# A change to a kernel

A Trainium2 kernel in raw Bass. Each change is traced through the code before it is run; then its result is given, and at the end why.

## The inputs

From the reference program:

~~~python
D_MODEL = 1024
BATCH = 1
SEQ = 1024
DEPTH = 1
SSM_HEADDIM = 64
SSM_HEADS = 16
SSM_INNER = SSM_HEADS * SSM_HEADDIM
SSM_GROUPS = 2
SSM_HPG = SSM_HEADS // SSM_GROUPS
SSM_STATE = 64
CONV_K = 4
CHUNK = 128
CONV_DIM = SSM_INNER + 2 * SSM_GROUPS * SSM_STATE
ATT_HEADS = 8
ATT_HEADDIM = 128
ATT_INNER = ATT_HEADS * ATT_HEADDIM
Q_BLOCK = 128
N_BRANCHES = 2
EPS = 1e-6
IN_SPLITS = (SSM_INNER, CONV_DIM, SSM_HEADS, ATT_INNER, ATT_INNER, ATT_INNER, ATT_INNER, ATT_HEADS, N_BRANCHES * D_MODEL)
IN_COLS = int(sum(IN_SPLITS))
CHUNK_2 = 64
D_MIX = D_MODEL
HEAD_DIM = 64
ATT_WIDTH = 3 * D_MIX // 8
ATT_HEADS_2 = ATT_WIDTH // HEAD_DIM
ATT_PAST_CHUNKS = 8
ATT_BAND = (ATT_PAST_CHUNKS + 1) * CHUNK_2
REL_CLIP = 128
ML_WIDTH = 3 * D_MIX // 8
ML_HEADS = ML_WIDTH // HEAD_DIM
CONV_WIDTH = 4
GLA_WIDTH = D_MIX - ATT_WIDTH - ML_WIDTH
GLA_HEADS = 4
GLA_DV = GLA_WIDTH // GLA_HEADS
GLA_DK = GLA_DV // 2
GLA_KW = GLA_HEADS * GLA_DK
GLA_RANK = 16
GLA_TAU = 16.0
def setup_inputs(seed=0):
    out = dict(first_inputs(seed))
    for name, value in second_inputs(seed + 1).items():
        if name != "x":
            out[name + "_2"] = value
    return out
def setup_inputs(seed=0):
    import zlib
    import numpy as np
    out = dict(_drawn_inputs(seed))
    spreads = {}
    factors = {'b_ada': 6.868,
     'norm_w': 3.819,
     'conv_b': 8.0,
     'd_skip': 129.427,
     'ssm_norm_w': 5.922,
     'b_gate': 21.34,
     'b_alpha_2': 4.986,
     'rel_bias_2': 8.0,
     'ml_norm_g_2': 3.247}
    for name, (base, spread) in spreads.items():
        noise = np.random.default_rng([zlib.crc32(name.encode()), seed]).standard_normal(out[name].shape)
        drawn = base * np.exp(spread * noise) if base else spread * noise
        out[name] = __import__('jax').numpy.asarray(drawn.astype(out[name].dtype))
    for name, factor in factors.items():
        out[name] = (out[name] * factor).astype(out[name].dtype)
    return out
~~~

## The kernel

This version passes the check below. Parts that the changes do not touch are left out, as marked.

~~~python
from contextlib import ExitStack
import concourse.bass as bass
from concourse import mybir
F32 = mybir.dt.float32
F32R = mybir.dt.float32r
ALU = mybir.AluOpType
ACT = mybir.ActivationFunctionType
AX = mybir.AxisListType
P = 128
T = 1024
D = 1024
KT = D // P
NT = T // P
HALF = 512
# ... lines 15 to 22 left out
FOX_HEADS, FOX_D = 8, 128
# ... lines 24 to 30 left out
PAIRS = 3
HD = 64
W2 = PAIRS * P
AQ, AK, AV, AG = 0, W2, 2 * W2, 3 * W2
MQ, MK, MV, MO = 4 * W2, 5 * W2, 6 * W2, 7 * W2
# ... lines 36 to 50 left out
VEC2 = {}
def _count(table, sizes):
    at = 0
# ... lines 54 to 72 left out
N_BAND = N_GG + 2
N_ML = N_BAND + 4 * PAIRS
# ... lines 75 to 77 left out
def build(nc, io, out):
    ctx = ExitStack()
    with ctx:
        def psum(name, shape):
            return ctx.enter_context(nc.psum_tensor(name, shape, F32))
        def sem(name):
            return ctx.enter_context(nc.semaphore(name))
        def scratch(name, shape):
            return nc.dram_tensor(name, shape, F32, kind="Internal").ap()
        base = (nc.sbuf_base + 63) // 64 * 64
# ... lines 88 to 93 left out
        arena_end = nc.sbuf_usable_end
        class Region:
            def __init__(self, at, end):
                self.at, self.end = at, end
            def __call__(self, name, shape, dt=F32):
                size = 4
                for s in shape[1:]:
                    size *= s
                t = nc.alloc_sbuf_tensor_at(name, shape, dt, offset=self.at)
                self.at += (size + 31) // 32 * 32
                assert self.at <= self.end, (name, self.at, self.end)
                return t
# ... lines 106 to 120 left out
        ident = cst("ident", [P, P])
# ... lines 122 to 124 left out
        vec2 = cst("vec2", [P, NVEC2])
# ... lines 126 to 137 left out
        def row(x, i):
            return x[:, bass.ds(i, 1), :].rearrange("p a t -> p (a t)")
        def dcol(vec, table, name, i):
            return vec[:, table[name][0]:table[name][1]][:, bass.ds(i, 1)]
        acc = psum("acc", [P, 2, 2 * HALF])
        work = psum("work", [P, 4, HALF])
# ... lines 144 to 153 left out
        ml_a_scr = scratch("ml_a_scr", [8, T])
# ... lines 155 to 174 left out
        def wait_here(eng, s, value):
            eng.wait_ge(s, value)
            if eng not in ticks:
                ticks[eng] = sem(f"tick{len(ticks)}")
            eng.sem_inc(ticks[eng], 1)
        def load_w(sp, n, src, adv=0):
            if n >= 2:
                wait_here(sp, lo_done, n - 1 + 2 * adv)
            sp.dma_start(w_raw[:, n % 2, :, :], src).then_inc(w_loaded[n % 2], 16)
        def split_hi(act, n, adv=0):
            act.wait_ge(w_loaded[n % 2], 16 * (n // 2 + 1) + 16 * adv)
            if n >= 2:
                act.wait_ge(mm_done, n - 1 + 2 * adv)
            act.activation(w_hi[:, n % 2, :, :], w_raw[:, n % 2, :, :], ACT.Copy).then_inc(hi_done, 1)
        def split_lo(dve, n, adv=0):
            dve.wait_ge(hi_done, n + 1 + 2 * adv)
            dve.tensor_tensor(w_lo[:, n % 2, :, :], w_raw[:, n % 2, :, :],
                              w_hi[:, n % 2, :, :].bitcast(F32), ALU.subtract).then_inc(lo_done, 1)
        def project(pe, n, x_hi, x_lo, adv=0, after=None):
# ... lines 194 to 206 left out
        def project_part(pe, n, part, m, adv=0):
            half, kpart = divmod(part, 2)
            if part == 0:
                pe.wait_ge(lo_done, n + 1 + 2 * adv)
            if kpart == 0:
                pe.wait_ge(fill_free, 2 * m + half + 1)
            for k in range(kpart * KT // 2, (kpart + 1) * KT // 2):
                passes = [(w_hi, ha_hi), (w_hi, ha_lo), (w_lo, ha_hi)]
                for i, (w, x) in enumerate(passes):
                    mm = pe.matmul(acc[:, 0, half * HALF:(half + 1) * HALF], w[:, n % 2, k, :],
                                   x[:, k, half * HALF:(half + 1) * HALF],
                                   start=(k == 0 and i == 0), stop=(k == KT - 1 and i == 2))
            if kpart:
                mm.then_inc(mm_done if half else half_done, 1)
        def read_half(act, n, half, m, dst, adv=0):
            if half:
                projected(act, n, adv=adv)
            else:
                act.wait_ge(half_done, m + 1)
            s = slice(half * HALF, (half + 1) * HALF)
            return act.activation(dst[:, s], acc[:, 0, s], ACT.Copy).then_inc(fill_free, 1)
        def projected(eng, n, adv=0):
            eng.wait_ge(mm_done, n + 1 + 2 * adv)
        def cols(w, off, width=P):
            return w.rearrange("(k p) c -> p k c", p=P)[:, :, bass.ds(off, width)]
# ... lines 232 to 290 left out
        ar = arena()
# ... lines 292 to 560 left out
        ar = arena()
# ... lines 562 to 755 left out
            def fill(n, parts):
                for part in parts:
                    project_part(pe, n, part, n - N_Z)
# ... lines 759 to 1001 left out
        ar = Region(at_arena + 8 * T * 4, arena_end)
        root4 = ar("root4", [P, T])
        rstd4 = ar("rstd4", [P, T])
        ar = arena()
# ... lines 1006 to 1026 left out
        def act_4(act):
            begin_stage(act, 4)
            norm4.act_root(act, root4)
            def sigmoid(j, b):
                act.wait_ge(g_loaded4[b], 16 * j + 16)
                act.activation(gate4[:, b, :], gate4[:, b, :], ACT.Sigmoid,
                               bias=dcol(vec1, VEC1, "b_gate", 2 * j + b)).then_inc(g_sigmoid, 1)
# ... lines 1034 to 1078 left out
        ar = arena()
# ... lines 1080 to 1090 left out
        last = (FOX_HEADS - 1) * T * 4
# ... lines 1092 to 1097 left out
        qk_done, logits_done, diag_done, max_done = sem("qk_done"), sem("logits_done"), sem("diag_done"), sem("max_done")
        exp_done, prob_done, p_turned, p_copied = sem("exp_done"), sem("prob_done"), sem("p_turned"), sem("p_copied")
        pv_done, y_gated, za_ready = sem("pv_done"), sem("y_gated"), sem("za_ready")
# ... lines 1101 to 1105 left out
        BANK_TILES = HALF // P
        def fox_chunks(t):
            first = sum((v + BANK_TILES) // BANK_TILES for v in range(t))
# ... lines 1109 to 1125 left out
        def pool_5(pool):
# ... lines 1127 to 1129 left out
            with pool.Fori(0, FOX_HEADS) as h:
# ... lines 1131 to 1137 left out
                for t in range(NT):
                    wait_here(pool, logits_done, FC * h + fox_chunks(t)[-1][0] + 1)
                    pool.affine_select(out=prob[:, t % 2, t * P:(t + 1) * P], in_=prob[:, t % 2, t * P:(t + 1) * P],
                                       compare_op=ALU.is_ge, fill=masked_fill, base=0, pattern=[[-1, P]],
                                       channel_multiplier=1).then_inc(diag_done, 1)
            end_stage(pool, 5)
        def pe_5(pe):
# ... lines 1145 to 1149 left out
            def head(h):
                def fill(part):
                    project_part(pe, N_FOX + 4 + part // 4, part % 4, FILLS2 + 4 * h + part // 4, adv=2 * h)
                def scores(t):
                    for c, a, b in fox_chunks(t):
                        if c >= 2:
                            pe.wait_ge(logits_done, FC * h + c - 1)
                        pe.matmul(work[:, c % 2, 0:(b - a) * P], q_t[:, t * P:(t + 1) * P], k_t[:, a * P:b * P],
                                  start=True, stop=True).then_inc(qk_done, 1)
# ... lines 1159 to 1167 left out
                def weigh_values(t):
                    for c, a, b in fox_chunks(t):
                        pe.wait_ge(p_copied, FC * h + c + 1)
                        for k in range(a, b):
                            mm = pe.matmul(acc[:, 1, t * P:(t + 1) * P], v_tok[:, k, :], prob_t[:, t % 2, k, :],
                                           start=(k == 0), stop=(k == t))
                    mm.then_inc(pv_done, 1)
# ... lines 1175 to 1197 left out
        def act_5(act):
# ... lines 1199 to 1205 left out
            def head(h, last=False):
                def exps(t):
                    act.wait_ge(max_done, NT * h + t + 1)
                    w = (t + 1) * P
                    act.activation(prob[:, t % 2, 0:w], prob[:, t % 2, 0:w], ACT.Exp, bias=neg_max[:, t % 2:t % 2 + 1],
                                   accum_out=row_sum[:, t % 2:t % 2 + 1]).then_inc(exp_done, 1)
                def read_next(t):
                    i, half = divmod(t, 2)
                    read_half(act, N_FOX + 4 + i, half, FILLS2 + 4 * h + i, next_tiles[i], adv=2 * h)
                    if half:
                        act.drain().then_inc(nxt_ready, 1)
# ... lines 1217 to 1289 left out
        ar = arena()
# ... lines 1291 to 1307 left out
        def act_6(act):
            begin_stage(act, 6)
            with act.Fori(0, 4) as j:
                for b in range(2):
                    split_hi(act, N_MIX2 + b + 1, adv=j)
                    act.wait_ge(g_loaded6[b], 16 * j + 16)
                    act.activation(gate6[:, b, :], gate6[:, b, :], ACT.Sigmoid,
                                   bias=vec1[:, VEC1["b_gate"][0] + 8:VEC1["b_gate"][1]][:, bass.ds(2 * j + b, 1)]
# ... lines 1316 to 1348 left out
        ar = Region(at_arena + big, arena_end)
        xt_tile = ar("xt_tile", [P, 2, T])
        ar = arena()
# ... lines 1352 to 1378 left out
        def act_7(act):
# ... lines 1380 to 1395 left out
            for i, (root, bank, eps) in enumerate(((root89, 2, eps2_col), (root8, 0, eps_col))):
                act.wait_ge(norm7.summed, norm7.tiles + i + 1)
                act.activation(root[:, :], work[:, bank:bank + 2, :], ACT.Sqrt, bias=eps[:, :],
                               scale=1.0 / D).then_inc(norm7.rooted, 1)
            end_stage(act, 7)
        def dve_7(dve):
# ... lines 1402 to 1405 left out
            with dve.Fori(0, 4) as j:
                for b in range(2):
# ... lines 1408 to 1411 left out
                    dve.scalar_tensor_tensor(row(res, 2 * j + b), acc[:, n % 2, :], ada[:, 16:24][:, bass.ds(2 * j + b, 1)],
                                             xt_tile[:, b, :], ALU.mult, ALU.add).then_inc(acc_free[n % 2], 1)
                    dve.drain().then_inc(res_done, 1)
                    dve.wait_ge(norm7.squared, norm7.tiles + 2 * j + b + 1)
                    dve.tensor_tensor(sums7[:, :, :], sums7[:, :, :], sq7[:, :, :], ALU.add).then_inc(squares_added, 1)
# ... lines 1417 to 1422 left out
        def pool_7(pool):
            begin_stage(pool, 7)
            with pool.Fori(0, 4) as j:
                for b in range(2):
                    wait_here(pool, res_done, 2 * j + b + 1)
                    pool.dma_start(xt_tile[:, b, :], row(xt_scr, 2 * j + b)).then_inc(xt_loaded[b], 16)
            end_stage(pool, 7)
        ar = Region(at_rest8, arena_end)
# ... lines 1431 to 1433 left out
        def sp_8(sp):
            wait_here(sp, lo_done, N_SMALL2 - 1)
            sp.dma_start(w_raw[:, N_SMALL2 % 2, :, 0:32], cols(w_in2f, MI, 32)).then_inc(w_loaded[N_SMALL2 % 2], 16)
            sp.dma_start(w_raw[:, N_SMALL2 % 2, :, 32:64], cols(w_in2f, MF, 32)).then_inc(w_part, 16)
            sp.dma_start(w_raw[:, N_SMALL2 % 2, :, 64:P], cols(w_in2f, GA, 64)).then_inc(w_part, 16)
# ... lines 1439 to 1441 left out
        w_in2f = w_in2.rearrange("a d c -> (a d) c")
# ... lines 1443 to 1453 left out
        def dve_8(dve):
# ... lines 1455 to 1462 left out
            for f in range(KT):
# ... lines 1464 to 1466 left out
                dve.tensor_tensor(ha_lo[:, f, :], h2_tile[:, f % 2, :], ha_hi[:, f, :].bitcast(F32),
                                  ALU.subtract).then_inc(x_lo_done, 1)
# ... lines 1469 to 1475 left out
        keep = Region(at_arena + (NCHUNK * (1 + CHUNK) * 4 + 31) // 32 * 32, arena_end)
        B_tok = keep("B_tok", [P, NT, 8])
        em_tok = keep("em_tok", [P, NT, 8])
        PAD = 3
        nxt = keep("nxt", [P, 4, T + 8])
        nxt_t = nxt[:, :, PAD:PAD + T]
        at_arena2 = keep.at
        y2 = Region(at_ya + big, at_ya + 2 * big)("y2", [P, KT, T])
        ar = Region(at_arena2, arena_end)
# ... lines 1485 to 1489 left out
        ar = Region(at_ya, at_ya + big)
        spm = {k: ar(f"spm_{k}", [32, T]) for k in ("u", "e", "relu", "s", "s2", "p")}
        ga_t = Region(ar.at, at_ya + big)("ga_t", [P, T])
        ig9 = ar("ig9", [32, T])
# ... lines 1494 to 1502 stand in the diff
            for j in range(2):
                load_w(sp, N_GG + j, cols(w_in2f, GG + P * j))
        def act_9(act):
            begin_stage(act, 9)
            def silu_gate(n, i):
                if n > N_MG + 1:
                    split_hi(act, n + 1)
                projected(act, n)
                act.activation(y2[:, i, :], acc[:, n % 2, :], ACT.Silu).then_inc(acc_free[n % 2], 1)
# ... lines 1512 to 1518 stand in the diff
            split_hi(act, N_MG + 2)
            softplus_al.act(act, spa["u"][:, :], spa["e"][:, :], spa["relu"][:, :])
# ... lines 1521 to 1531 stand in the diff
            for i in range(4):
                n = N_BAND + i
                split_hi(act, n + 1)
                projected(act, n)
                act.activation(nxt_t[:, i, :], acc[:, n % 2, :], ACT.Copy).then_inc(acc_free[n % 2], 1)
            act.drain().then_inc(nxt_ready, 4)
            end_stage(act, 9)
# ... lines 1539 to 1572 stand in the diff
            softplus_ml.dve_series(dve, *(spm[k][:, :] for k in ("relu", "s", "s2", "p")))
            dve.drain()
            lf = spm["e"]
# ... lines 1576 to 1587 stand in the diff
            split_lo(dve, N_BAND)
            dve.drain()
            la = spa["u"]
            dve.tensor_scalar(la[:, :], spa["p"][:, :], -1.0 / GLA_TAU, None, ALU.mult)
            dve.drain()
            for c in range(NCHUNK):
                dve.tensor_tensor_scan(b_gla[:, c, 1:1 + CHUNK], la[:, c * CHUNK:(c + 1) * CHUNK],
                                       zero_col[:, :].to_broadcast([P, CHUNK]), 0.0, ALU.add, ALU.add)
            for i in range(4):
# ... lines 1597 to 1603 stand in the diff
            pool.memset(b_gla[:, :, 0:1], 0.0)
            pool.memset(nxt[:, :, 0:PAD], 0.0)
            with pool.Fori(0, ML_HEADS) as h:
                pool.dma_start(bias_rows[:, P - 1:3 * P - 1],
                               rel_rev[bass.ds(h, 1), 0:2 * P].rearrange("a r -> (a r)").partition_broadcast(P)
                               ).then_inc(bias_moved, 16)
                wait_here(pool, bias_moved, 64 * h + 16)
                pool.tensor_copy(bias_rows[:, 0:P - 1], bias_rows[:, P - 1:P].to_broadcast([P, P - 1]))
                pool.tensor_copy(bias_rows[:, 3 * P - 1:3 * P], bias_rows[:, P - 1:P])
                pool.tensor_copy(bias_tile[:, 0:3 * P], bias_rows[:, P - 1:P].to_broadcast([P, 3 * P]))
# ... lines 1614 to 1620 left out
                pool.memset(bias_tile[0:HD, BANDW - HD:BANDW], MASKED)
                pool.memset(bias_tile[HD:P, 0:HD], MASKED)
                pool.drain()
# ... lines 1624 to 1632 stand in the diff
        ar = Region(at_arena2, arena_end)
        bq = ar("bq", [P, T])
        bk = ar("bk", [P, T])
# ... lines 1636 to 1639 left out
        ar = Region(at_ya, at_ya + big)
# ... lines 1641 to 1643 left out
        att_tok = ar("att_tok", [P, 2 * NT, HD])
        BU = 2 * NT
# ... lines 1646 to 1651 left out
        HD_SCALE = float(HD) ** -0.5
        def band_tiles(u):
            return min(u // 2, BAND_TILES - 1) + 1
        def band_chunks(u):
            first = sum(1 if band_tiles(v) <= 4 else 2 for v in range(u))
            n = band_tiles(u)
            return [(first, 0, n)] if n <= 4 else [(first, 0, 3), (first + 1, 3, n)]
        def pair_chunks(m):
            first = band_chunks(2 * m)[0][0]
# ... lines 1661 to 1676 left out
        def pe_10(pe):
            begin_stage(pe, 10)
            with pe.Fori(0, PAIRS) as p:
                def fill(q):
                    project_part(pe, N_BAND + 4 + q // 4, q % 4, FILLS + 4 * p + q // 4, adv=2 * p)
                def scores(m, i):
                    k0 = m + 1 - band_tiles(2 * m)
                    for c, u, a, b in pair_chunks(m)[i]:
                        r = u % 2
                        if c >= 2:
                            pe.wait_ge(logits_done, C5 + BC * p + c // 2 * 2)
                        pe.matmul(work[:, r, 0:(b - a) * P], bq[r * HD:(r + 1) * HD, m * P:(m + 1) * P],
                                  bk[r * HD:(r + 1) * HD, (k0 + a) * P:(k0 + b) * P], start=True, stop=True).then_inc(qk_done, 1)
                def turn_probs(u):
                    pe.wait_ge(exp_done, U5 + BU * p + u + 1)
# ... lines 1692 to 1698 left out
                def weigh_values(u):
                    m, r = divmod(u, 2)
                    n = band_tiles(u)
                    for c, a, b in band_chunks(u):
                        pe.wait_ge(p_copied, C5 + BC * p + c + 1)
                        for t in range(a, b):
                            mm = pe.matmul(acc[:, 1, u * HD:(u + 1) * HD], band_pt[:, u % 2, t, :],
                                           bv_tok[:, m + 1 - n + t, r * HD:(r + 1) * HD], start=(t == 0), stop=(t == n - 1))
                    mm.then_inc(pv_done, 1)
# ... lines 1708 to 1733 left out
        def act_10(act):
            begin_stage(act, 10)
            with act.Fori(0, PAIRS) as p:
                def exps(u):
                    act.wait_ge(max_done, U5 + BU * p + u + 1)
                    w = band_tiles(u) * P
                    act.activation(band_p[:, u % 4, 0:w], band_p[:, u % 4, 0:w], ACT.Exp, bias=band_max[:, u:u + 1],
                                   accum_out=band_sum[:, u:u + 1]).then_inc(exp_done, 1)
                def read_next(h):
                    i, half = divmod(h, 2)
                    read_half(act, N_BAND + 4 + i, half, FILLS + 4 * p + i, nxt_t[:, i, :], adv=2 * p)
# ... lines 1745 to 1761 left out
        def dve_10(dve):
            begin_stage(dve, 10)
            dve.drain().then_inc(band_gated, 1)
            with dve.Fori(0, PAIRS) as p:
# ... lines 1766 to 1770 left out
                for m in range(NT):
                    w = band_tiles(2 * m) * P
                    for chunks in pair_chunks(m):
                        for c, u, a, b in chunks:
                            if m >= 2 and a == 0:
                                dve.wait_ge(p_turned, C5 + BC * p + band_chunks(u - 3)[0][0])
                            dve.wait_ge(qk_done, C5 + BC * p + c + 1)
                            dve.scalar_tensor_tensor(band_p[:, u % 4, a * P:b * P], work[:, u % 2, 0:(b - a) * P], HD_SCALE,
                                                     band_bias[:, u % 2, BANDW - w + a * P:BANDW - w + b * P],
                                                     ALU.mult, ALU.add).then_inc(logits_done, 1)
# ... lines 1781 to 1784 left out
                    if m % 2 == 1:
                        split_lo(dve, N_BAND + 5 + m // 2, adv=2 * p)
                dve.wait_ge(pv_done, U5 + BU * p + BU)
                dve.reciprocal(band_inv[:, :], band_sum[:, :])
                dve.drain()
                dve.tensor_tensor(att_tok[:, :, :], acc[:, 1, :].rearrange("p (u d) -> p u d", d=HD),
                                  band_inv[:, :].unsqueeze(2).to_broadcast([P, BU, HD]), ALU.mult).then_inc(tok_done, 1)
                dve.wait_ge(feat_turned, p + 1)
                dve.tensor_tensor(row(y2, p), work[:, 2:4, :].rearrange("p a b -> p (a b)"), row(y2, p), ALU.mult)
# ... lines 1794 to 1800 stand in the diff
        mv_tok = ar("mv_tok", [P, 2 * NT, HD + 1])
        den = ar("den", [P, 2 * NT])
# ... lines 1803 to 1916 stand in the diff
                for b in range(NT):
                    mm = pe.transpose(acc[:, 1, b * P:(b + 1) * P], h_tok[:, 2 * b:2 * b + 2, :], ident[:, :])
                mm.then_inc(feat_turned, 1)
# ... lines 1920 to 1962 stand in the diff
                act.drain().then_inc(acc_free[a], 4 * PAIRS)
# ... lines 1964 to 2002 stand in the diff
                dve.tensor_reduce(ss11[:, :], h_sq[:, :, :], AX.X, ALU.add).then_inc(ss_ready, 1)
                dve.wait_ge(root_ready, p + 1)
                dve.reciprocal(den[:, :], root11[:, :])
# ... lines 2006 to 2013 stand in the diff
            end_stage(dve, 11)
        ar = Region(at_arena2, arena_end)
        gq_t = ar("gq_t", [P, T])
# ... lines 2017 to 2057 left out
        N_TAIL = N_OUT2 + KT
# ... lines 2059 to 2066 left out
        def early(x, n):
            return x[:, n % 2, 0:K_EARLY, :]
        def load_early(sp, f):
            n = N_OUT2 + f
            wait_here(sp, lo_done, n - 1)
            sp.dma_start(early(w_raw, n), cols(w_out2, f * P)[:, 0:K_EARLY, :]).then_inc(w_loaded[n % 2], 16)
# ... lines 2073 to 2108 left out
        def pe_12(pe):
            begin_stage(pe, 12)
            pe.wait_ge(nxt_ready, NXT_READY)
            for c in range(NCHUNK):
                for i in range(2):
                    at = c * 2 + i
# ... lines 2115 to 2130 left out
            def turn_keys(c):
# ... lines 2132 to 2135 left out
                pe.transpose(work[:, 3, 0:P], k_dec[:, b, :], ident[:, :]).then_inc(kdec_turned, 1)
# ... lines 2137 to 2354 left out
        late = Region(at_ha + 2 * T * 4, at_ha + big)
# ... lines 2356 to 2375 left out
        def pe_13(pe):
            def finish(t, h, f):
# ... lines 2378 to 2383 left out
                for k in range(2):
                    if t == 0:
                        pe.wait_ge(x_lo_done, LO_SPLITS[13] + K_EARLY + k + 1)
                    n, at = (N_TAIL + j) % 2, k * (KT // 2) + i
# ... lines 2388 to 2437 left out
        def _(sp):
# ... lines 2439 to 2453 left out
        def _(act):
# ... lines 2455 to 2469 left out
        def _(pe):
# ... lines 2471 to 2520 left out
def kernel(**inputs):
# ... lines 2522 to 2527 left out
    io = {name: nc.dram_tensor(f"in_{name}", a.shape, F32, kind="ExternalInput").ap() for name, a in arrays.items()}
# ... lines 2529 to 2532 left out
~~~

## The check

Each version is built for the chip and then run in the instruction-level simulator with its race detector on. The run must end, and the outputs must be finite and agree with the reference within bounds. A version can fail by a data race, a semaphore race, a deadlock, NaN or inf, wrong values, a read of memory that it has not written, or a refusal by the build. The simulator fills memory that was never written with NaN and refuses most reads of bytes that still belong to an earlier tile.

## Change 1, to the kernel above

~~~diff
--- before.py
+++ after.py
@@ -1494,9 +1494,10 @@
         f9 = ar("f9", [32, T])
         m9, em9 = spm["relu"], spm["s2"]
         softplus_ml, softplus_al = Softplus(1), Softplus(2)
-        gates_read, alpha_mul, m_ready, em_ready = sem("gates_read"), sem("alpha_mul"), sem("m_ready"), sem("em_ready")
-        ab_ready, turned9 = sem("ab_ready"), sem("turned9")
-        rstd8_ready = sem("rstd8_ready")
+        gates_act, gates_pe, gates_dve = sem("gates_act"), sem("gates_pe"), sem("gates_dve")
+        GATES_READ, EM_READY = 1, 2
+        ALPHA_MUL, GATES_TURNED = 1, 2
+        M_READY, AB_READY, RSTD8_READY = 1, 2, 3
         def sp_9(sp):
             for j in range(1, PAIRS):
                 load_w(sp, N_MG + j, cols(w_in2f, MG + P * j))
@@ -1512,7 +1513,7 @@
             act.wait_ge(res_saved, 16)
             act.activation(ig9[:, :], acc[0:32, N_SMALL2 % 2, :], ACT.Identity, bias=gate_bias2[0:32, :])
             act.activation(ga_t[64:64 + GLA_RANK, :], acc[64:64 + GLA_RANK, N_SMALL2 % 2, :], ACT.Copy)
-            act.drain().then_inc(gates_read, 1)
+            act.drain().then_inc(gates_act, 1)
             split_hi(act, N_MG + 1)
             softplus_ml.act(act, spm["u"][:, :], spm["e"][:, :], spm["relu"][:, :])
             silu_gate(N_MG, 3)
@@ -1521,11 +1522,11 @@
             for j in range(1, PAIRS):
                 silu_gate(N_MG + j, 3 + j)
             split_hi(act, N_GG + 1)
-            act.wait_ge(m_ready, 1)
-            act.activation(em9[:, :], m9[:, :], ACT.Exp, scale=-1.0).then_inc(em_ready, 1)
+            act.wait_ge(gates_dve, M_READY)
+            act.activation(em9[:, :], m9[:, :], ACT.Exp, scale=-1.0).then_inc(gates_act, 1)
             projected(act, N_GG)
             act.activation(y2[:, 6, :], acc[:, N_GG % 2, :], ACT.Silu).then_inc(acc_free[N_GG % 2], 1)
-            act.wait_ge(turned9, 1)
+            act.wait_ge(gates_pe, GATES_TURNED)
             for dst, bank in ((B_tok, 2), (em_tok, 3)):
                 act.activation(dst[:, :, :], work[:, bank, 0:NT * 32].rearrange("p (t h) -> p t h", h=32)[:, :, 0:8], ACT.Copy)
             silu_gate(N_GG + 1, 7)
@@ -1539,34 +1540,34 @@
         def pe_9(pe):
             begin_stage(pe, 9)
             project(pe, N_MG, ha_hi, ha_lo)
-            pe.wait_ge(gates_read, 1)
+            pe.wait_ge(gates_act, GATES_READ)
             for h in range(2):
                 mm = pe.matmul(work[:, h, :], w_alpha[64:64 + GLA_RANK, :],
                                ga_t[64:64 + GLA_RANK, h * HALF:(h + 1) * HALF], start=True, stop=True)
-            mm.then_inc(alpha_mul, 1)
+            mm.then_inc(gates_pe, 1)
             for j in range(1, PAIRS):
                 project(pe, N_MG + j, ha_hi, ha_lo)
             project(pe, N_GG, ha_hi, ha_lo)
-            pe.wait_ge(ab_ready, 1)
-            pe.wait_ge(em_ready, 1)
+            pe.wait_ge(gates_dve, AB_READY)
+            pe.wait_ge(gates_act, EM_READY)
             for src, bank in ((spm["u"], 2), (em9, 3)):
                 for i in range(NT):
                     mm = pe.transpose(work[:, bank, i * 32:(i + 1) * 32], src[:, i * P:(i + 1) * P], ident[0:32, 0:32])
-            mm.then_inc(turned9, 1)
+            mm.then_inc(gates_pe, 1)
             project(pe, N_GG + 1, ha_hi, ha_lo)
             for i in range(4):
                 project(pe, N_BAND + i, ha_hi, ha_lo)
             end_stage(pe, 9)
         def dve_9(dve):
             begin_stage(dve, 9)
-            dve.wait_ge(gates_read, 1)
+            dve.wait_ge(gates_act, GATES_READ)
             dve.tensor_scalar(spm["u"][:, :], acc[32:64, N_SMALL2 % 2, :], gate_bias2[32:64, :], -1.0, ALU.add,
                               ALU.mult).then_inc(acc_free[N_SMALL2 % 2], 1)
             dve.drain().then_inc(softplus_ml.ready, 1)
             split_lo(dve, N_MG + 1)
             softplus_ml.dve_ratio(dve, *(spm[k][:, :] for k in ("e", "s", "s2")))
             split_lo(dve, N_MG + 2)
-            dve.wait_ge(alpha_mul, 1)
+            dve.wait_ge(gates_pe, ALPHA_MUL)
             dve.tensor_scalar(spa["u"][:, :], work[:, 0:2, :].rearrange("p a b -> p (a b)"),
                               vec2[:, VEC2["b_alpha_2"][0]:VEC2["b_alpha_2"][1]], -1.0, ALU.add, ALU.mult)
             dve.drain().then_inc(softplus_al.ready, 1)
@@ -1576,12 +1577,12 @@
             dve.tensor_scalar(lf[:, :], spm["p"][:, :], -1.0, None, ALU.mult)
             dve.drain()
             dve.tensor_tensor_scan(f9[:, :], lf[:, :], zero_col[0:32, :].to_broadcast([32, T]), 0.0, ALU.add, ALU.add)
-            dve.tensor_tensor_scan(m9[:, :], lf[:, :], ig9[:, :], 0.0, ALU.add, ALU.max).then_inc(m_ready, 1)
+            dve.tensor_tensor_scan(m9[:, :], lf[:, :], ig9[:, :], 0.0, ALU.add, ALU.max).then_inc(gates_dve, 1)
             dve.drain()
             split_lo(dve, N_GG)
             dve.tensor_tensor(spm["u"][:, :], ig9[:, :], f9[:, :], ALU.subtract)
             dve.tensor_tensor(spm["s"][:, :], f9[:, :], m9[:, :], ALU.subtract)
-            dve.drain().then_inc(ab_ready, 1)
+            dve.drain().then_inc(gates_dve, 1)
             softplus_al.dve_ratio(dve, *(spa[k][:, :] for k in ("e", "s", "s2")))
             split_lo(dve, N_GG + 1)
             softplus_al.dve_series(dve, *(spa[k][:, :] for k in ("relu", "s", "s2", "p")))
@@ -1597,7 +1598,7 @@
                 split_lo(dve, N_BAND + i + 1)
                 if i == 1:
                     dve.reciprocal(root8[:, :], root8[:, :])
-                    dve.drain().then_inc(rstd8_ready, 1)
+                    dve.drain().then_inc(gates_dve, 1)
             end_stage(dve, 9)
         def pool_9(pool):
             begin_stage(pool, 9)
@@ -1624,9 +1625,9 @@
                 pool.dma_start(bias_scr[bass.ds(h, 1), :, :].rearrange("a q w -> q (a w)"), bias_tile[:, :]
                                ).then_inc(bias_moved, 16)
                 wait_here(pool, bias_moved, 64 * h + 64)
-            pool.wait_ge(rstd8_ready, 1)
+            pool.wait_ge(gates_dve, RSTD8_READY)
             pool.dma_start(root8_scr, root8[:, :]).then_inc(sums_saved, 16)
-            pool.wait_ge(ab_ready, 1)
+            pool.wait_ge(gates_dve, AB_READY)
             pool.dma_start(ml_a_scr, spm["s"][0:8, :]).then_inc(sums_saved, 16)
             pool.wait_ge(sums_saved, 64)
             end_stage(pool, 9)
@@ -1794,7 +1795,6 @@
                 dve.drain().then_inc(band_gated, 1)
             end_stage(dve, 10)
         ar = Region(at_arena2, arena_end)
-        at_conv = ar.at
         ml_conv = ar("ml_conv", [P, 2, T])
         mq_t = ar("mq_t", [P, T])
         mk_t = ar("mk_t", [P, T])
@@ -1803,114 +1803,115 @@
         den_abs = ar("den_abs", [P, 2 * NT])
         ss11 = ar("ss11", [P, 2 * NT])
         root11 = ar("root11", [P, 2 * NT])
+        w_key = ar("w_key", [P, NT, 2])
+        ml_decay = ar("ml_decay", [P, NT])
+        ml_state = ar("ml_state", [P, NT - 1, HD + 1])
         ar = Region(at_ya, at_ya + big)
-        BLOCKS = NT * (NT + 1) // 2
-        at_pt = ar.at
-        ml_pt = ar("ml_pt", [P, BLOCKS, P])
-        h_sq = Region(at_pt, ar.at)("h_sq", [P, 2 * NT, HD])
-        at_so = ar.at
+        ml_pt = ar("ml_pt", [P, 2, NT, P])
         so = ar("so", [P, T])
         h_tok = ar("h_tok", [P, 2 * NT, HD])
-        rows_ya = ar
-        ar = Region(at_arena2 + 20 * T + 512, arena_end)
+        mk_tok = ar("mk_tok", [P, 2 * NT, HD])
+        h_sq = ar("h_sq", [P, 2 * NT, HD])
         a_bc = ar("a_bc", [P, 2, T])
-        rows_conv, rows_so = Region(at_conv, at_conv + 2 * T * 4), Region(at_so, at_so + T * 4)
-        row1_at = [rows_ya, rows_conv, rows_conv, rows_so, rows_ya, rows_conv, ar, ar]
-        ml_pt1 = [place(f"ml_pt1_{jb}", [P, NT - jb, P]) for jb, place in enumerate(row1_at)]
-        ROW_IN_SO = row1_at.index(rows_so)
+        q_in = Region(at_arena2 + 20 * T + 3072, arena_end)("q_in", [P, T])
+        a_end = a_bc[:, :, P - 1::P]
         abc_loaded, ml_gated = sem("abc_loaded"), sem("ml_gated")
-        ml_conved, mqk_ready, so_ready = sem("ml_conved"), sem("mqk_ready"), sem("so_ready")
+        ml_conved, mqk_ready = sem("ml_conved"), sem("mqk_ready")
         d_done, pt_done, pt_masked = sem("d_done"), sem("pt_done"), sem("pt_masked")
+        ml_args, ml_gates = sem("ml_args"), sem("ml_gates")
+        OUT_GATE, EXPONENTIALS = 1, 2
+        key_steps, state_steps = sem("key_steps"), sem("state_steps")
+        KEYS_TURNED, STATES_MADE = 1, 2
+        KEYS_WEIGHED, STATES_CHAINED = 1, 3
         V10, U10, C10, FILLS10 = V5 + PAIRS, U5 + PAIRS * BU, C5 + PAIRS * BC, FILLS + PAIRS * 4
         ss_ready, root_ready = sem("ss_ready"), sem("root_ready")
         SLOTS = HALF // (HD + 1)
         out_banks = [acc[:, 1, 0:HALF], acc[:, 1, HALF:2 * HALF], work[:, 2, :]]
-        START_FILLS = 5
-        MID_FILLS = {0: (2, 2), 1: (1, 1), 2: (1, 0), 3: (1, 0)}
-        LAST_FILLS = 16 - START_FILLS - sum(a + b for a, b in MID_FILLS.values())
-        def pt_row(r, jb):
-            if r:
-                return ml_pt1[jb][:, :, :].rearrange("p a b -> p (a b)")
-            at = jb * NT - jb * (jb - 1) // 2
-            return ml_pt[:, at:at + NT - jb, :].rearrange("p a b -> p (a b)")
-        def ml_chunks(jb):
-            widths = [(NT - v) * P for v in range(jb + 1)]
-            first = 2 * sum((w + HALF - 1) // HALF for w in widths[:-1])
-            return [[(first + 2 * i + r, r, a, min(a + HALF, widths[-1])) for r in range(2)]
-                    for i, a in enumerate(range(0, widths[-1], HALF))]
-        MC = 2 * sum(((NT - jb) * P + HALF - 1) // HALF for jb in range(NT))
+        ROUND = HALF // P
+        LAST_FILLS = 7
         def slot_groups():
             for g in range(0, 2 * NT, SLOTS):
                 n = min(SLOTS, 2 * NT - g)
                 yield slice(g, g + n), n, out_banks[g // SLOTS][:, 0:n * (HD + 1)].rearrange("p (u e) -> p u e", e=HD + 1)
+        def pair_half(r):
+            return slice(r * HD, (r + 1) * HD)
         def sp_11(sp):
-            for i, off in enumerate((MQ, MK, MV, MO)):
-                load_w(sp, N_ML + i, cols(w_in2f, off))
-            with sp.Fori(0, PAIRS - 1) as p:
+            for p in range(PAIRS):
                 for i, off in enumerate((MQ, MK, MV, MO)):
-                    load_w(sp, N_ML + 4 + i, cols(w_in2f, off + P + P * p), adv=2 * p)
+                    load_w(sp, N_ML + 4 * p + i, cols(w_in2f, off + P * p))
         def pool_11(pool):
             begin_stage(pool, 11)
             pool.memset(mv_tok[:, :, HD:HD + 1], 1.0)
             zero_fill = pool.to_reg(0.0)
-            with pool.Fori(0, PAIRS) as p:
-                wait_here(pool, ml_gated, p + 1)
+            for p in range(PAIRS):
+                if p:
+                    pool.wait_ge(d_done, BU * p)
+                    pool.wait_ge(ml_args, p)
                 for r in range(2):
-                    pool.dma_start(a_bc[:, r, :], ml_a_scr[bass.ds(2 * p + r, 1), :].rearrange("a t -> (a t)").partition_broadcast(P)
+                    pool.dma_start(a_bc[:, r, :], ml_a_scr[2 * p + r:2 * p + r + 1, :].rearrange("a t -> (a t)").partition_broadcast(P)
                                    ).then_inc(abc_loaded, 16)
-                wait_here(pool, so_ready, p + 1)
-                pool.tensor_tensor(row(y2, 3 + p), row(y2, 3 + p), so[:, :], ALU.mult)
-                for u in range(BU):
-                    wait_here(pool, pt_done, MC * p + ml_chunks(u // 2)[0][u % 2][0] + 1)
-                    diag = pt_row(u % 2, u // 2)[:, 0:P]
-                    pool.affine_select(out=diag, in_=diag, compare_op=ALU.is_ge, fill=zero_fill, base=0,
-                                       pattern=[[1, P]], channel_multiplier=-1).then_inc(pt_masked, 1)
+                for c in range(NT):
+                    for r in range(2):
+                        pool.wait_ge(d_done, BU * p + 2 * c + r + 1)
+                        diag = ml_pt[:, r, c, :]
+                        pool.affine_select(out=diag, in_=diag, compare_op=ALU.is_ge, fill=zero_fill, base=0,
+                                           pattern=[[1, P]], channel_multiplier=-1).then_inc(pt_masked, 1)
             end_stage(pool, 11)
         def pe_11(pe):
             begin_stage(pe, 11)
-            with pe.Fori(0, PAIRS) as p:
+            for p in range(PAIRS):
                 def fill(q):
-                    project_part(pe, N_ML + 4 + q // 4, q % 4, FILLS10 + 4 * p + q // 4, adv=2 * p)
-                def scores(jb, i):
-                    for c, r, a, b in ml_chunks(jb)[i]:
-                        if c >= 2:
-                            pe.wait_ge(pt_done, MC * p + c // 2 * 2)
-                        pe.matmul(work[:, r, 0:b - a], mk_t[r * HD:(r + 1) * HD, jb * P:(jb + 1) * P],
-                                  mq_t[r * HD:(r + 1) * HD, jb * P + a:jb * P + b], start=True, stop=True).then_inc(qk_done, 1)
-                def weigh_values(tb, r):
-                    s = 2 * tb + r
-                    o = out_banks[s // SLOTS][:, s % SLOTS * (HD + 1):(s % SLOTS + 1) * (HD + 1)]
-                    pe.wait_ge(pt_masked, BU * p + s + 1)
-                    pe.wait_ge(pt_done, MC * p + ml_chunks(tb)[-1][r][0] + 1)
-                    for jb in range(tb + 1):
-                        mm = pe.matmul(o, pt_row(r, jb)[:, (tb - jb) * P:(tb - jb + 1) * P], mv_tok[:, 2 * jb + r, :],
-                                       start=(jb == 0), stop=(jb == tb))
-                    mm.then_inc(pv_done, 1)
-                pe.wait_ge(ml_gated, p + 1)
+                    project_part(pe, N_ML + 4 * (p + 1) + q // 4, q % 4, FILLS10 + 4 * p + q // 4)
+                def scores(i):
+                    if p or i:
+                        pe.wait_ge(pt_done, 4 * p + 2 * i)
+                    for c in range(i * ROUND, (i + 1) * ROUND):
+                        at = slice(c * P, (c + 1) * P)
+                        for r in range(2):
+                            mm = pe.matmul(work[:, r, (c % ROUND) * P:(c % ROUND + 1) * P], mk_t[pair_half(r), at],
+                                           mq_t[pair_half(r), at], start=True, stop=True)
+                    mm.then_inc(qk_done, 1)
+                def values(c):
+                    for r in range(2):
+                        s = 2 * c + r
+                        o = out_banks[s // SLOTS][:, s % SLOTS * (HD + 1):(s % SLOTS + 1) * (HD + 1)]
+                        mm = pe.matmul(o, ml_pt[:, r, c, :], mv_tok[:, s, :], start=True, stop=(c == 0))
+                        if c:
+                            mm = pe.matmul(o, q_in[pair_half(r), c * P:(c + 1) * P], ml_state[pair_half(r), c - 1, :],
+                                           start=False, stop=True)
+                    return mm
                 pe.wait_ge(nxt_ready, N5 + 4 * (PAIRS + 1) + 4 * p)
                 for b in range(NT):
                     mm = pe.transpose(work[:, 2 + b // 4, (b % 4) * P:(b % 4 + 1) * P], nxt_t[:, 2, b * P:(b + 1) * P], ident[:, :])
                 mm.then_inc(v_turned, 1)
-                for q in range(START_FILLS):
+                for q in range(5):
                     fill(q)
                 pe.wait_ge(mqk_ready, 2 * p + 2)
-                parts = iter(range(START_FILLS, 16))
-                scores(0, 0)
-                fill(next(parts))
-                scores(0, 1)
+                scores(0)
                 pe.wait_ge(v_ready, V10 + p + 1)
-                for tb in range(NT):
-                    early, late = MID_FILLS[tb] if tb in MID_FILLS else (0, 0)
-                    for _ in range(early - (tb == 0)):
-                        fill(next(parts))
-                    if tb + 1 < NT:
-                        scores(tb + 1, 0)
-                    weigh_values(tb, 0)
-                    for _ in range(late):
-                        fill(next(parts))
-                    if tb + 1 < NT and len(ml_chunks(tb + 1)) > 1:
-                        scores(tb + 1, 1)
-                    weigh_values(tb, 1)
+                for b in range(NT):
+                    mm = pe.transpose(work[:, 2 + b // 4, (b % 4) * P:(b % 4 + 1) * P], mk_t[:, b * P:(b + 1) * P], ident[:, :])
+                mm.then_inc(key_steps, 1)
+                fill(5)
+                scores(1)
+                fill(6)
+                pe.wait_ge(state_steps, 3 * p + KEYS_WEIGHED)
+                for c in range(NT - 1):
+                    for r in range(2):
+                        mm = pe.matmul(work[pair_half(r), 3, c * (HD + 1):(c + 1) * (HD + 1)], mk_tok[:, 2 * c + r, :],
+                                       mv_tok[:, 2 * c + r, :], start=True, stop=True)
+                mm.then_inc(key_steps, 1)
+                fill(7)
+                pe.wait_ge(ml_gated, p + 1)
+                pe.wait_ge(state_steps, 3 * p + STATES_CHAINED)
+                pe.wait_ge(pt_done, 4 * p + 2)
+                for c in range(ROUND):
+                    values(c)
+                fill(8)
+                pe.wait_ge(pt_done, 4 * p + 4)
+                for c in range(ROUND, NT):
+                    mm = values(c)
+                mm.then_inc(pv_done, 1)
                 for q in range(16 - LAST_FILLS, 16):
                     fill(q)
                 pe.wait_ge(tok_done, PAIRS + p + 1)
@@ -1920,43 +1921,41 @@
             end_stage(pe, 11)
         def act_11(act):
             begin_stage(act, 11)
-            with act.Fori(0, PAIRS) as p:
+            for p in range(PAIRS):
                 def read_next(h):
                     i, half = divmod(h, 2)
-                    read_half(act, N_ML + 4 + i, half, FILLS10 + 4 * p + i, nxt_t[:, i, :], adv=2 * p)
-                def exps(jb):
+                    return read_half(act, N_ML + 4 * (p + 1) + i, half, FILLS10 + 4 * p + i, nxt_t[:, i, :])
+                def exps(c):
                     for r in range(2):
-                        if r and jb == ROW_IN_SO:
-                            act.wait_ge(pt_masked, BU * p + 1)
-                        act.activation(pt_row(r, jb), a_bc[:, r, jb * P:], ACT.Exp,
-                                       bias=B_tok[:, jb, :][:, bass.ds(2 * p + r, 1)]).then_inc(d_done, 1)
-                split_hi(act, N_ML + 5, adv=2 * p)
-                act.activation(so[:, :], nxt_t[:, 3, :], ACT.Sigmoid).then_inc(so_ready, 1)
+                        act.activation(ml_pt[:, r, c, :], a_bc[:, r, c * P:(c + 1) * P], ACT.Exp,
+                                       bias=B_tok[:, c, 2 * p + r:2 * p + r + 1]).then_inc(d_done, 1)
+                split_hi(act, N_ML + 4 * (p + 1) + 1)
+                act.activation(so[:, :], nxt_t[:, 3, :], ACT.Sigmoid).then_inc(ml_gates, 1)
                 act.wait_ge(v_turned, V10 + p + 1)
                 act.activation(mv_tok[:, :, 0:HD], work[:, 2:4, :].rearrange("p a (b d) -> p (a b) d", d=HD),
                                ACT.Copy).then_inc(v_ready, 1)
+                act.wait_ge(abc_loaded, 32 * p + 32)
+                for c in range(NT):
+                    exps(c)
+                act.wait_ge(ml_args, p + 1)
+                act.activation(w_key[:, :, :], w_key[:, :, :], ACT.Exp)
+                act.activation(ml_decay[:, 1:NT - 1], ml_decay[:, 1:NT - 1], ACT.Exp)
+                act.activation(q_in[:, P:], q_in[:, P:], ACT.Exp)
+                act.drain().then_inc(ml_gates, 1)
                 for i, dst in enumerate((mq_t, mk_t)):
                     act.wait_ge(ml_conved, 2 * p + i + 1)
                     act.activation(dst[:, :], ml_conv[:, i, :], ACT.Silu).then_inc(mqk_ready, 1)
                     read_next(i)
-                act.drain()
-                act.wait_ge(abc_loaded, 32 * p + 32)
-                exps(0)
-                split_hi(act, N_ML + 6, adv=2 * p)
-                exps(1)
+                split_hi(act, N_ML + 4 * (p + 1) + 2)
                 read_next(2)
-                exps(2)
                 read_next(3)
-                split_hi(act, N_ML + 7, adv=2 * p)
-                exps(3)
+                split_hi(act, N_ML + 4 * (p + 1) + 3)
                 read_next(4)
-                for jb in range(4, NT):
-                    exps(jb)
                 read_next(5)
-                split_hi(act, N_ML + 8, adv=2 * p)
-                read_next(6)
+                split_hi(act, N_ML + 4 * (p + 1) + 4)
                 act.wait_ge(ss_ready, p + 1)
                 act.activation(root11[:, :], ss11[:, :], ACT.Sqrt, bias=eps_col[:, :], scale=1.0 / HD).then_inc(root_ready, 1)
+                read_next(6)
                 read_next(7)
                 act.drain().then_inc(nxt_ready, 4)
             for a in range(2):
@@ -1964,39 +1963,71 @@
             end_stage(act, 11)
         def dve_11(dve):
             begin_stage(dve, 11)
+            dve.memset(ml_decay[:, 0:1], 0.0)
             dve.drain().then_inc(ml_gated, 1)
-            with dve.Fori(0, PAIRS) as p:
+            def args(p):
+                dve.wait_ge(abc_loaded, 32 * p + 32)
+                dve.tensor_tensor(w_key[:, :, :], B_tok[:, :, 2 * p:2 * p + 2], a_end.rearrange("p r c -> p c r"), ALU.add)
+                for r in range(2):
+                    h = pair_half(r)
+                    dve.tensor_tensor(ml_decay[h, 1:NT], a_end[h, r, 1:NT], a_end[h, r, 0:NT - 1], ALU.subtract)
+                    dve.tensor_tensor(q_in[h, P:].rearrange("p (c t) -> p c t", t=P),
+                                      a_bc[h, r, P:].rearrange("p (c t) -> p c t", t=P),
+                                      a_end[h, r, 0:NT - 1].unsqueeze(2).to_broadcast([HD, NT - 1, P]), ALU.subtract)
+                dve.drain().then_inc(ml_args, 1)
+            args(0)
+            for p in range(PAIRS):
+                n = N_ML + 4 * (p + 1)
                 dve.wait_ge(nxt_ready, N5 + 4 * (PAIRS + 1) + 4 * p)
                 for i in range(2):
                     conv_taps(dve, ml_conv[:, i, :], lambda k: nxt[:, i, k:k + T],
-                              lambda k: vec2[:, VEC2["conv_w_2"][0] + 2 * PAIRS * k + PAIRS * i:][:, bass.ds(p, 1)]
+                              lambda k: vec2[:, VEC2["conv_w_2"][0] + 2 * PAIRS * k + PAIRS * i + p:][:, 0:1]
                               ).then_inc(ml_conved, 1)
                     if i == 0:
-                        split_lo(dve, N_ML + 5, adv=2 * p)
-                for jb in range(NT):
-                    for i, chunks in enumerate(ml_chunks(jb)):
-                        for c, r, a, b in chunks:
-                            if i == 0:
-                                dve.wait_ge(d_done, BU * p + 2 * jb + r + 1)
-                            dve.wait_ge(qk_done, C10 + MC * p + c + 1)
-                            pt = pt_row(r, jb)[:, a:b]
-                            dve.scalar_tensor_tensor(pt, work[:, r, 0:b - a], HD_SCALE, pt, ALU.mult, ALU.mult).then_inc(pt_done, 1)
-                    if jb in (0, 1, 4):
-                        split_lo(dve, N_ML + 6 + (0, 1, 4).index(jb), adv=2 * p)
-                dve.wait_ge(pv_done, U10 + BU * p + BU)
-                for us, n, out11 in slot_groups():
+                        split_lo(dve, n + 1)
+                dve.wait_ge(ml_gates, 2 * p + OUT_GATE)
+                dve.tensor_tensor(row(y2, 3 + p), row(y2, 3 + p), so[:, :], ALU.mult)
+                def weigh(i):
+                    for r in range(2):
+                        if r == 0:
+                            dve.wait_ge(pt_masked, BU * p + 2 * ROUND * (i + 1))
+                            dve.wait_ge(qk_done, C10 + 2 * p + i + 1)
+                        pt = ml_pt[:, r, i * ROUND:(i + 1) * ROUND, :].rearrange("p c t -> p (c t)")
+                        dve.scalar_tensor_tensor(pt, work[:, r, :], HD_SCALE, pt, ALU.mult, ALU.mult).then_inc(pt_done, 1)
+                weigh(0)
+                dve.wait_ge(ml_gates, 2 * p + EXPONENTIALS)
+                dve.wait_ge(key_steps, 2 * p + KEYS_TURNED)
+                dve.scalar_tensor_tensor(mk_tok[:, :, :], work[:, 2:4, :].rearrange("p a (b d) -> p (a b) d", d=HD), HD_SCALE,
+                                         w_key[:, :, :].rearrange("p c r -> p (c r)").unsqueeze(2).to_broadcast([P, 2 * NT, HD]),
+                                         ALU.mult, ALU.mult).then_inc(state_steps, 1)
+                weigh(1)
+                dve.tensor_tensor(q_in[:, P:], q_in[:, P:], mq_t[:, P:], ALU.mult).then_inc(state_steps, 1)
+                split_lo(dve, n + 2)
+                dve.wait_ge(key_steps, 2 * p + STATES_MADE)
+                for c in range(NT - 1):
+                    s_loc = work[:, 3, c * (HD + 1):(c + 1) * (HD + 1)]
+                    if c == 0:
+                        last = dve.tensor_copy(ml_state[:, 0, :], s_loc)
+                    else:
+                        dve.drain()
+                        last = dve.scalar_tensor_tensor(ml_state[:, c, :], ml_state[:, c - 1, :], ml_decay[:, c:c + 1], s_loc,
+                                                        ALU.mult, ALU.add)
+                last.then_inc(state_steps, 1)
+                split_lo(dve, n + 3)
+                dve.wait_ge(pv_done, U10 + p + 1)
+                for us, n_us, out11 in slot_groups():
                     dve.tensor_copy(den[:, us], out11[:, :, HD])
                 dve.drain()
                 dve.scalar_tensor_tensor(den_abs[:, :], den[:, :], -1.0, den[:, :], ALU.mult, ALU.max)
                 dve.drain()
                 dve.tensor_tensor(den[:, :].rearrange("p (t r) -> p t r", r=2), den_abs[:, :].rearrange("p (t r) -> p t r", r=2),
-                                  em_tok[:, :, bass.ds(2 * p, 2)], ALU.max)
+                                  em_tok[:, :, 2 * p:2 * p + 2], ALU.max)
                 dve.drain()
                 dve.reciprocal(den_abs[:, :], den[:, :])
                 dve.drain()
-                for us, n, out11 in slot_groups():
+                for us, n_us, out11 in slot_groups():
                     dve.tensor_tensor(h_tok[:, us, :], out11[:, :, 0:HD],
-                                      den_abs[:, us].unsqueeze(2).to_broadcast([P, n, HD]), ALU.mult)
+                                      den_abs[:, us].unsqueeze(2).to_broadcast([P, n_us, HD]), ALU.mult)
                 dve.drain()
                 dve.tensor_tensor(h_sq[:, :, :], h_tok[:, :, :], h_tok[:, :, :], ALU.mult)
                 dve.drain()
@@ -2006,8 +2037,10 @@
                 dve.drain()
                 dve.tensor_tensor(h_tok[:, :, :], h_tok[:, :, :], den[:, :].unsqueeze(2).to_broadcast([P, 2 * NT, HD]),
                                   ALU.mult).then_inc(tok_done, 1)
+                split_lo(dve, n + 4)
+                if p + 1 < PAIRS:
+                    args(p + 1)
                 dve.wait_ge(feat_turned, PAIRS + p + 1)
-                dve.wait_ge(pt_masked, BU * p + BU)
                 dve.scalar_tensor_tensor(row(y2, 3 + p), acc[:, 1, :], dcol(vec2, VEC2, "ml_norm_g_2", p), row(y2, 3 + p),
                                          ALU.mult, ALU.mult)
                 dve.drain().then_inc(ml_gated, 1)
~~~

### Trace

1. Hunks in order.
 - Stage 9 names: seven semaphores become `gates_act`, `gates_pe` and `gates_dve` with step constants. The act, pe, dve and pool waits are renamed to match.
 - Stage 11 layout: `ml_pt` shrinks to [P,2,NT,P]. `w_key`, `ml_decay`, `ml_state`, `mk_tok` and `q_in` are new, and `h_sq` and `a_bc` move.
 - sp_11 and pool_11 are unrolled, and the pool no longer multiplies y2.
 - pe_11: diagonal scores, key transposes into work banks 2 and 3, local states in bank 3, and outputs made of a diagonal part plus a state part.
 - act_11: diagonal exps plus three new exps.
 - dve_11: `args`, `weigh`, key weighting, a state chain, and later `split_lo` calls.

2. Does any merged gate semaphore have two incrementing engines? `gates_act` is incremented by ACT's drain (1) and then the em9 activation (2). `gates_pe` is incremented by the alpha matmul (1) and the last transpose (2). `gates_dve` is incremented by the m9 scan (1), the drain after `spm["s"]` (2) and the `root8` drain (3). One engine each, in program order. The pool's wait for 3 and then 2 is satisfied by the same DVE sequence, so every value names one event.

3. Space. From `at_arena2`: 8192+4096+4096 = 16384; mv_tok 4160 gives 20544; four 64-byte tiles give 20800; w_key 64 gives 20864; ml_decay 32 gives 20896; ml_state 7*65*4=1820, padded to 1824, gives 22720. `q_in` starts at 20480+3072=23552, so there is no overlap, and it ends at 27648. The old layout reached 20992+8192+1024+512=30720 in the same arena. In `at_ya`: 8192+4096+4096+4096+4096+8192 = 32768. y2, [P,8,T], fills a region of size `big`, so `big` is at least 32768, and the assertion is `<=`. It fits exactly.

4. Weight indices. The old pair p used n=N_ML+4+i with adv=2p, so waits were n+1+4p. The new n=N_ML+4(p+1)+i gives the same number, and 16*(n//2+1) grows by 32 per pair as 16*adv did. SP loads N_ML..N_ML+11 as before. Parity is unchanged.

5. The mathematics. With a=f-m and B=ig-f, the old weight is exp(a_t+B_j). The new local weight is exp(B_j+a_end[c]), the chain factor is exp(a_end[c]-a_end[c-1]), and the query factor is exp(a_t-a_end[c-1]); the product telescopes. HD_SCALE enters once, in `pt` or in `mk_tok`. The ones column carries the denominator through the state. `ml_decay[:, 1:NT-1]` is exponentiated at columns 1..6, exactly those the chain reads.

6. Shapes. `w_key` is [P,8,2] from B_tok[:, :, 2p:2p+2] plus a_end as [P,8,2]. `q_in[h, P:]` is [64,7,128] and so is its broadcast operand; both SBUF inputs start at partition 0 or 64 together. Transposed keys put head r of block b at slot 2b+r, matching (c r). State matmuls are [128,64] by [128,65] onto partitions 0..63 or 64..127, columns up to 455 of bank 3. The state part of the output has both operands on `pair_half(r)`.

7. Accumulation bits. In `values`, `start=True` on slot s is followed directly by `start=False` on the same slot. The Trainium skill, on the PSUM page, says `first_mm` clears bits over the bank and quadrants; earlier slots in the bank are already complete and their data stays. K=64 matmuls on different row halves are separated by a K=128 one, while in `scores` the halves use banks 0 and 1.

8. Does PE overwrite banks still read? `scores(1)` waits pt_done 4p+2, after both reads of weigh(0). Key transposes wait v_ready. State matmuls wait state_steps 3p+1, after DVE read banks 2 and 3. Values wait 3p+3, and slots 14 and 15 in bank 2 come later. acc[:,1] waits ml_gated p+1. The next pair's v transposes follow tok_done, which follows the drained reads of bank 2. No conflict.

9. mv_tok's ones column was ordered by `pt_masked` on PE, and that wait is gone. Who orders it now? Pool memset precedes its affine_selects; weigh(0) waits pt_masked 16p+8 before `mk_tok` increments state_steps, which PE awaits. Closed.

10. `a_bc` reuse. The DMA for p=1 waits d_done 16 and ml_args 1: ACT's sixteen exps and DVE's args(0) are finished. Both waits on abc_loaded (64) need both DMAs in full. `mq_t` read by DVE in the q_in product follows qk_done, which follows mqk_ready. `q_in`, `ml_state`, `ml_pt` and `mk_tok` are rewritten only after pv_done or ss_ready. `so` is rewritten after ss_ready, itself after DVE's y2 product. `w_key` is exponentiated behind ml_args and read behind ml_gates 2p+2. Chain steps have a drain between them.

11. Deadlock, pair p. PE fill 4 needs split_lo(n+1) between the convolutions and read_next(0), which follows the first SiLU: available. weigh(0) needs scores(0), already issued. weigh(1) needs scores(1), which needs only weigh(0) and fill 5. split_lo(n+2) needs split_hi(n+2), after read_next(1), satisfied by fill 3. States precede fill 7; read_next(3) and split_hi(n+3) follow it; PE's wait for the chain comes before split_lo(n+3) on DVE. pv_done precedes fill 9. split_hi(n+4) needs fill 11, reachable with fill_free from read_next(2) and (3). ss_ready follows, then fills 12 to 15, with fill 14 freed by read_next(5). split_lo(n+4) and args(p+1) come after tok_done; the pool can load by then. The middle and last pairs repeat this; the last pair skips args, and its n+4 load is left out but was needed before too.

12. Did removing PE's and the pool's early ml_gated waits at p=0 expose stage 10's buffers? `begin_stage` is left out. Old ACT wrote `so` and old DVE wrote `ml_conv` over stage 10 storage directly behind it, so the printed code relies on it as a barrier.

13. No fault was found. The riskiest new access is the state matmul's read of mv_tok and mk_tok with bank 3 rewritten, closed by `pe.wait_ge(state_steps, 3 * p + KEYS_WEIGHED)`. What remains is in unseen lines: a stage 12 count or removed name. The forecast is a pass.

Verdict before the run: it passes the check (chance of passing: 84 in 100).

### Result

The version failed with a data race.

~~~text
PsumBankConflict: PSUM bank conflict (core 0): PE WRITE(acc) and the earlier PE WRITE(acc) both use PSUM bank 2, partitions 0-31, and nothing orders them: the earlier instruction is PE instruction #7318 and engine PE is only synchronized with PE instructions through #7302. PSUM collision: two Tensor Engine matmuls from different row tiles (stationary operands at SBUF partitions 0 and 64, tiling mode 64x128) write the same PSUM bank quadrant (partitions 0-127 and 0-127) without ordering. The PE array runs different row tiles of one tiling mode concurrently; on trn2 this is NRT error 1004 (PSUM_COLLISION) at 4 or more fp32 columns per matmul and silently wrong sums at 1-2 columns.
Prior Instruction I-7207 :  PE Matmult out=[dt.float32@acc_set+1154:[[2048, 128], [1, 65]]] in=[dt.float32@ml_state_187_set:[[455, 64], [1, 65]], dt.float32@q_in_194_set+128:[[1024, 64], [1, 128]]] start_tensor_calc=False stop_tensor_calc=True tile_size=(64, 128) tile_position=(0, 0) 
Current Instruction I-7209 :  PE Matmult out=[dt.float32@acc_set+1219:[[2048, 128], [1, 65]]] in=[dt.float32@ml_state_187_set+29120:[[455, 64], [1, 65]], dt.float32@q_in_194_set+65664:[[1024, 64], [1, 128]]] start_tensor_calc=False stop_tensor_calc=True tile_size=(64, 128) tile_position=(64, 0) 
~~~

## Trying a fix

The message names two state products of `values(1)`. Offset 1154 is 1024 + 2 * 65, slot 2, with its stationary at partition 0. Offset 1219 is slot 3, at partition 64. `SLOTS` is 7, so the change's consecutive `s // SLOTS` places both in bank 2 of `acc`. Step 7 took the K=128 product between them as a separator, but this check does not accept it as ordering the two row tiles, and PE has no wait between them. The change's `q_in` by `ml_state` matmuls on `pair_half(r)` set this off. Each row tile needs its own bank. Chunks 1 to 7 of one head are exactly seven slots. Chunk 0 has no state product, so both its slots can share work bank 2. This needs no wait per chunk. `scores` already separates its halves by bank.

~~~diff
--- before.py
+++ after.py
@@ -1831,7 +1831,6 @@
         LAST_FILLS = 7
         def slot_groups():
-            for g in range(0, 2 * NT, SLOTS):
-                n = min(SLOTS, 2 * NT - g)
-                yield slice(g, g + n), n, out_banks[g // SLOTS][:, 0:n * (HD + 1)].rearrange("p (u e) -> p u e", e=HD + 1)
+            for bank, us, n in ((0, slice(2, 2 * NT, 2), SLOTS), (1, slice(3, 2 * NT, 2), SLOTS), (2, slice(0, 2), 2)):
+                yield us, n, out_banks[bank][:, 0:n * (HD + 1)].rearrange("p (u e) -> p u e", e=HD + 1)
         def pair_half(r):
             return slice(r * HD, (r + 1) * HD)
@@ -1875,5 +1874,6 @@
                     for r in range(2):
                         s = 2 * c + r
-                        o = out_banks[s // SLOTS][:, s % SLOTS * (HD + 1):(s % SLOTS + 1) * (HD + 1)]
+                        bank, at = (r, c - 1) if c else (2, r)
+                        o = out_banks[bank][:, at * (HD + 1):(at + 1) * (HD + 1)]
                         mm = pe.matmul(o, ml_pt[:, r, c, :], mv_tok[:, s, :], start=True, stop=(c == 0))
                         if c:
~~~

Bank 2 of `acc` now takes state products only from row tile 0, and bank 3 only from row tile 64. Work bank 2 takes only K=128 value products, written earlier than before but after `KEYS_WEIGHED`. The groups hold 7 + 7 + 2 slots, and their stepped slices keep `den` and `h_tok` in token order. Stepped slicing is already used by `a_end`. The main risk is a later fault that the first stop hid, perhaps in stage 12's left-out lines. Chance of passing: 80 in 100.

The patched version passed the check.

The run confirms that one bank per row tile removes the reported conflict; the patched version was not run on a chip. The patch cures the fault, adds no wait and keeps the change whole. "Each row tile needs its own bank" is too strong, since a semaphore wait between the two would also do. The forecast's "takes only K=128 value products" leaves out the value and key transposes, which also write work bank 2.

## Why change 1 failed

The deciding rule is in the message and in the Trainium skill's PSUM page: different row tiles may not access one PSUM bank at the same time, and software must order them. Before the change, every value product of stage 11 was a full-height `pt_row` by `mv_tok` matmul, so no two of them came from different row tiles.

The run does not show whether a chip would meet the collision. The message speaks of row tiles of one tiling mode running concurrently, and here a full-height matmul is issued between the two state products.

The trace in hindsight. The forecast was wrong at step 7. It saw the row halves and dismissed them: "K=64 matmuls on different row halves are separated by a K=128 one". It assumed that an intervening instruction orders its neighbours. Listing operand start partitions (0, 64) beside output banks for c=1 would have given the pair.

The same step was right about `scores`: there r selects both the row half and the bank, and the patched version gives the state products of chunks 1 to 7 that same property. Step 6 noted that both state operands are on `pair_half(r)` but checked only shapes. Step 8 asked only whether PE overwrites banks still being read, not whether two PE writes collide. Step 13 consequently named the wrong access as the riskiest. The space sums in step 3 and the slot placement in step 8 recount correctly.

To carry over. When a change adds matmuls with fewer than 128 contraction rows, list each one's stationary start partition and output bank; two different row tiles of one tiling mode in one bank and quadrant need separate banks, or a wait or an explicit drain between them, and this check does not accept a full-height matmul in between as ordering them.
